# A change to a kernel

A Trainium2 kernel in Tile. Each change is traced through the code before it is run; then its result is given, and at the end why.

## The inputs

From the reference program:

~~~python
D_MODEL = 1024
BATCH = 1
SEQ = 256
DEPTH = 1
N_MIXERS = 3
N_LAYERS_A = len(range(0, DEPTH, N_MIXERS))
N_LAYERS_B = len(range(1, DEPTH, N_MIXERS))
N_LAYERS_C = len(range(2, DEPTH, N_MIXERS))
DEEPNORM_ALPHA = (2.0 * DEPTH) ** 0.25
DEEPNORM_BETA = (8.0 * DEPTH) ** -0.25
LN_EPS = 1e-5
A_HEADS = 8
A_HEAD_DIM = D_MODEL // A_HEADS
MOBA_BLOCK = 256
MOBA_TOPK = 3
MOBA_Q_CHUNK = 16
REL_BUCKETS = 32
REL_MAX_DIST = 128
B_GROUPS = 8
B_WIDTH = 2 * D_MODEL
B_CHUNK = 128
C_HEADS = 4
C_KEY_DIM = D_MODEL // 2
C_VAL_DIM = D_MODEL
C_DK = C_KEY_DIM // C_HEADS
C_DV = C_VAL_DIM // C_HEADS
C_GATE_RANK = 16
C_GATE_NORMALIZER = 16.0
C_CHUNK = 64
C_IN_WIDTH = 2 * C_KEY_DIM + 2 * C_VAL_DIM + C_GATE_RANK
N_EXPERTS = 32
TOP_K = 4
D_EXPERT = D_MODEL
SWIGLU_LIMIT = 7.0
SWIGLU_ALPHA = 1.702
MOE_ROW_BLOCK = 128
kernel_name = "hybrid_moba_gmlp_gla_moe_deepnorm"
_drawn_inputs = setup_inputs
def setup_inputs(seed: int = 0) -> dict:
    key = jax.random.key(seed)
    ks = jax.random.split(key, 23)
    f32 = jnp.float32
    D = D_MODEL
    def nrm(k, shape, scale):
        return jax.random.normal(k, shape, f32) * scale
    return {
        "x": nrm(ks[0], (BATCH, SEQ, D), 1.0),
        "rel_bias": nrm(ks[1], (REL_BUCKETS, A_HEADS), 0.5),
        "a_w_in": nrm(ks[2], (N_LAYERS_A, D, 3 * D), D ** -0.5),
        "a_w_out": nrm(ks[3], (N_LAYERS_A, D, D), D ** -0.5 * DEEPNORM_BETA),
        "b_w_in": nrm(ks[4], (N_LAYERS_B, D, 2 * B_WIDTH), D ** -0.5),
        "b_ln_g": 1.0 + nrm(ks[5], (N_LAYERS_B, B_WIDTH), 0.02),
        "b_ln_b": nrm(ks[6], (N_LAYERS_B, B_WIDTH), 0.02),
        "b_w_s": nrm(ks[7], (N_LAYERS_B, B_GROUPS, B_CHUNK, B_CHUNK), B_CHUNK ** -0.5),
        "b_b_s": 1.0 + nrm(ks[8], (N_LAYERS_B, B_GROUPS, B_CHUNK), 0.02),
        "b_w_out": nrm(ks[9], (N_LAYERS_B, B_WIDTH, D), B_WIDTH ** -0.5 * DEEPNORM_BETA),
        "c_w_in": nrm(ks[10], (N_LAYERS_C, D, C_IN_WIDTH), D ** -0.5),
        "c_w_gk_up": nrm(ks[11], (N_LAYERS_C, C_GATE_RANK, C_KEY_DIM), C_GATE_RANK ** -0.5),
        "c_b_gk": nrm(ks[12], (N_LAYERS_C, C_KEY_DIM), 0.1),
        "c_norm_g": 1.0 + nrm(ks[13], (N_LAYERS_C, C_DV), 0.02),
        "c_w_out": nrm(ks[14], (N_LAYERS_C, C_VAL_DIM, D), C_VAL_DIM ** -0.5 * DEEPNORM_BETA),
        "ln_g": 1.0 + nrm(ks[15], (DEPTH, 2, D), 0.02),
        "ln_b": nrm(ks[16], (DEPTH, 2, D), 0.02),
        "moe_w_router": nrm(ks[17], (DEPTH, D, N_EXPERTS), D ** -0.5),
        "moe_b_router": nrm(ks[18], (DEPTH, N_EXPERTS), 0.01),
        "moe_w_gate_up": nrm(ks[19], (DEPTH, N_EXPERTS, D, 2 * D_EXPERT), D ** -0.5),
        "moe_b_gate_up": nrm(ks[20], (DEPTH, N_EXPERTS, 2 * D_EXPERT), 0.01),
        "moe_w_down": nrm(ks[21], (DEPTH, N_EXPERTS, D_EXPERT, D), D_EXPERT ** -0.5 * DEEPNORM_BETA),
        "moe_b_down": nrm(ks[22], (DEPTH, N_EXPERTS, D), 0.01),
    }
def setup_inputs(seed=0):
    import zlib
    import numpy as np
    out = dict(_drawn_inputs(seed))
    spreads = {}
    factors = {'moe_b_router': 3.173, 'moe_b_gate_up': 8.0, 'moe_b_down': 8.0}
    for name, (base, spread) in spreads.items():
        noise = np.random.default_rng([zlib.crc32(name.encode()), seed]).standard_normal(out[name].shape)
        drawn = base * np.exp(spread * noise) if base else spread * noise
        out[name] = __import__('jax').numpy.asarray(drawn.astype(out[name].dtype))
    for name, factor in factors.items():
        out[name] = (out[name] * factor).astype(out[name].dtype)
    return out
~~~

## The kernel

This version passes the check below.

~~~python
import itertools
import math
from contextlib import ExitStack
import numpy as np
import concourse.bass as bass
import concourse.tile as tile
from concourse import mybir
from concourse._compat import with_exitstack
F32 = mybir.dt.float32
FR = mybir.dt.float32r
BF = mybir.dt.bfloat16
I32 = mybir.dt.int32
U32 = mybir.dt.uint32
AF = mybir.ActivationFunctionType
OP = mybir.AluOpType
AX = mybir.AxisListType
PSUM = bass.MemoryType.PSUM
DRAM = bass.MemoryType.DRAM
S, D, H, DH = 256, 1024, 8, 128
NE, TOPK = 32, 4
KT = D // 128
CAP = 64
OFF = 1000.0
ALPHA = 2.0 ** 0.25
EPS = 1e-5
LIMIT = 7.0
SW_ALPHA = 1.702
NEG = -1.0e30
BIG = 3.0e38
BUCKETS, MAX_DIST = 32, 128
W_SLOTS = 24
CONV = 3
C_ID, C_IOTA, C_E32, C_TRI, C_EV, C_CV, C_PM, C_LN = 0, 128, 256, 288, 416, 512, 608, 609
C_W = C_LN + 4 * KT
def shape_consts():
    c = np.zeros((128, C_LN), np.float32)
    c[:, C_ID:C_ID + 128] = np.eye(128)
    c[:, C_IOTA:C_IOTA + 128] = np.arange(128) % CAP - OFF
    c[:, C_E32:C_E32 + 32] = np.arange(32)
    c[:, C_TRI:C_TRI + 128] = np.triu(np.ones((128, 128)), 1)
    c[:, C_EV:C_EV + 96] = np.tile(np.arange(32), 3)
    c[:, C_CV:C_CV + 96] = np.repeat(CAP * np.arange(1, 4), 32)
    c[:, C_PM] = np.arange(128) % 32
    rel = np.arange(256)
    half = BUCKETS // 2
    nf = np.maximum(rel, 1).astype(np.float32)
    large = half + (np.log(nf / np.float32(half)) / np.float32(math.log(MAX_DIST / half))
                    * np.float32(BUCKETS - half)).astype(np.int32)
    bucket = np.where(rel < half, rel, np.minimum(large, BUCKETS - 1))
    onehot = (np.arange(BUCKETS)[:, None] == bucket[None, :]).astype(np.float32)
    return c, onehot
@with_exitstack
def tile_decoder_layer(ctx: ExitStack, tc, a, out):
    nc = tc.nc
    ctx.enter_context(tc.manual_schedule())
    cst = ctx.enter_context(tc.tile_pool(name="cst", bufs=1))
    wp = ctx.enter_context(tc.tile_pool(name="wp", bufs=W_SLOTS))
    dr = ctx.enter_context(tc.tile_pool(name="dr", bufs=1, space=DRAM))
    def small(name, w, p=128, dt=F32):
        return cst.tile([p, w], dt, name=name)
    c = small("c", C_W)
    posm = cst.tile([128, 2, NE], F32, name="posm")
    gates = cst.tile([128, 2, NE], F32, name="gates")
    om = small("om", 96)
    n_i = small("n_i", 1, dt=I32)
    ones = small("ones", 128)
    eps = small("eps", 1)
    ident = c[:, C_ID:C_ID + 128]
    iotam = c[:, C_IOTA:C_IOTA + 128]
    e32 = c[:, C_E32:C_E32 + 32]
    tri = c[:, C_TRI:C_TRI + 128]
    gbT = c[:, C_LN:C_LN + 4 * KT]
    used = [0]
    w_tiles = {}
    def slot(name, dt=F32):
        used[0] += 1
        assert used[0] <= W_SLOTS
        return wp.tile([128, 2048], dt, name=name, tag="w")
    def free_slots():
        return W_SLOTS - used[0]
    def drop(n=1):
        used[0] -= n
        prefetch()
    def source(key):
        kind, e, k = key
        if kind == "in":
            return a["w_in"][e, :, k * 4:(k + 1) * 4, :]
        if kind == "out":
            return a["w_out"][k * 256:(k + 1) * 256, :].rearrange("(k p) c -> p k c", k=2)
        if kind == "gu":
            return a["w_gu"][e, k * 128:(k + 1) * 128, :].rearrange("(o p) c -> p o c", o=1)
        return a["w_dn"][e, k * 256:(k + 1) * 256, :].rearrange("(k p) c -> p k c", k=2)
    ORDER = [0, 2, 1, 3, 4, 5]
    todo = [("in", b, i) for b in ORDER for i in range(2)] + [("out", 0, j) for j in range(4)]
    for e in range(NE):
        todo += [("gu", e, k) for k in range(KT)] + [("dn", e, j) for j in range(4)]
    todo.reverse()
    reserve = [W_SLOTS]
    def fetch(pieces=1):
        key = todo.pop()
        src = source(key)
        t = slot("w")
        k = src.shape[1]
        for i in range(pieces):
            ks = slice(i * k // pieces, (i + 1) * k // pieces)
            nc.sync.dma_start(t.rearrange("p (k c) -> p k c", k=k)[:, ks], src[:, ks])
        w_tiles[key] = t
    def prefetch():
        while todo and free_slots() > reserve[0]:
            fetch(1 if len(todo) > 1 else 2)
    def take(key):
        return w_tiles[key]
    def done(key):
        w_tiles.pop(key)
        drop()
    def split(key, hi_engine, pieces=2, between=None):
        w = take(key)
        hi, lo = slot("whi", FR), slot("wlo", FR)
        n = 2048 // pieces
        for i in range(pieces):
            s = slice(i * n, (i + 1) * n)
            hi_engine(hi[:, s], w[:, s])
            nc.vector.tensor_tensor(lo[:, s], w[:, s], hi[:, s].bitcast(F32), op=OP.subtract)
            if between:
                between(i)
        w_tiles["hi", key], w_tiles["lo", key] = hi, lo
        done(key)
    def done_split(key):
        done(("hi", key))
        done(("lo", key))
    def act_copy(o, i):
        nc.scalar.copy(o, i)
    HALVES = (slice(0, 512), slice(512, 1024))
    LAST = (slice(512, 768), slice(768, 1024))
    class Stats:
        def __init__(self, pool, tag, parts=2):
            self.st = pool.tile([128, parts, 6], F32, name=f"st_{tag}")
            self.t = pool.tile([128, 8], F32, name=f"rs_{tag}")
            self.mean, self.var, self.sd, self.v, self.u, self.rstd = (self.t[:, i:i + 1] for i in range(6))
        def add(self, i, r):
            nc.vector.bn_stats(self.st[:, i], r)
        def root(self):
            nc.vector.bn_aggr(self.t[:, 0:2], self.st.rearrange("p a b -> p (a b)"))
            nc.scalar.activation(self.sd, self.var, AF.Sqrt, bias=eps)
            nc.vector.tensor_scalar(self.v, self.var, EPS, None, op0=OP.add)
        def finish(self):
            y, u = self.rstd, self.u
            nc.vector.reciprocal(y, self.sd)
            nc.vector.scalar_tensor_tensor(u, y, y, self.v, op0=OP.mult, op1=OP.mult)
            nc.vector.tensor_scalar(u, u, -0.5, 1.5, op0=OP.mult, op1=OP.add)
            nc.vector.tensor_scalar(y, y, u, None, op0=OP.mult)
        def normal(self, r):
            for s in HALVES:
                nc.vector.tensor_scalar(r[:, s], r[:, s], self.mean, self.rstd, op0=OP.subtract, op1=OP.mult)
    hctx = ExitStack()
    hp = hctx.enter_context(tc.tile_pool(name="hp", bufs=1))
    pacc = hctx.enter_context(tc.tile_pool(name="pacc", bufs=4, space=PSUM))
    psc = hctx.enter_context(tc.tile_pool(name="psc", bufs=2, space=PSUM))
    p1 = hctx.enter_context(tc.tile_pool(name="p1", bufs=1, space=PSUM))
    xh, xl = (slot(n, FR).rearrange("p (k s) -> p k s", k=KT) for n in ("xh", "xl"))
    BT, QT, V = (slot(n) for n in ("BT", "QT", "V"))
    x, gb1, V = (t.rearrange("p (t d) -> p t d", t=2) for t in (BT, QT, V))
    BT, QT, KTt = (t.rearrange("p (h s) -> p h s", h=H) for t in (BT, QT, slot("KTt")))
    rb = hp.tile([32, H], F32, name="rb")
    oh = hp.tile([32, 256], F32, name="oh")
    rrow = hp.tile([H, 383], F32, name="rrow")
    router = hp.tile([128, KT + 1, NE], F32, name="router")
    wr, br = router[:, :KT], router[:, KT]
    oh_, ol_ = xh, xl
    xT = slot("xT")
    xT3 = xT.rearrange("p (k s) -> p k s", k=KT)
    key0 = todo.pop()
    w0 = slot("w")
    w_tiles[key0] = w0
    w03 = w0.rearrange("p (k c) -> p k c", k=4)
    X_PARTS = (slice(0, 1), slice(1, 4), slice(4, 8))
    for i in range(4):
        if i < 2:
            nc.sync.dma_start(xT3[:, X_PARTS[i]], a["xT"][:, X_PARTS[i]])
        nc.sync.dma_start(w03[:, i:i + 1], source(key0)[:, i:i + 1])
    nc.sync.dma_start(xT3[:, X_PARTS[2]], a["xT"][:, X_PARTS[2]])
    fetch(2)
    nc.sync.dma_start(rb, a["rel_bias"])
    nc.sync.dma_start(oh, a["onehot"])
    for _ in range(4):
        fetch()
    nc.vector.memset(ones, 1.0)
    nc.vector.memset(eps, EPS)
    warm = p1.tile([128, 512], F32, name="p_tp")
    for i in range(9):
        nc.tensor.matmul(warm[:, :128], ones, ones, start=i == 0, stop=i == 8)
    nc.vector.memset(rrow[:, 0:127], NEG)
    rd = dr.tile([H, 383], F32, name="rd")
    def rel_bias():
        pr = p1.tile([128, 512], F32, name="p_tp")
        nc.tensor.matmul(pr[:H, :256], rb, oh, start=True, stop=True)
        nc.vector.tensor_copy(rrow[:, 127:383], pr[:H, :256])
        nc.sync.dma_start(rd, rrow)
        fetch()
        nc.sync.dma_start(BT, bass.AP(tensor=rd.tensor, offset=rd.offset,
                                      ap=[[1, 128], [383, H], [1, S]]))
        nc.sync.dma_start(c, a["consts"])
        nc.sync.dma_start(router.rearrange("p k e -> p (k e)"), a["router"])
    def split_x(s):
        xhf, xlf = (t.rearrange("p k s -> p (k s)") for t in (xh, xl))
        act_copy(xhf[:, s], xT[:, s])
        nc.vector.tensor_tensor(xlf[:, s], xT[:, s], xhf[:, s].bitcast(F32), op=OP.subtract)
    split_x(slice(0, 256))
    split(key0, act_copy, 4, lambda i: split_x(slice(256 << i, 512 << i)) if i < 2 else None)
    split_x(slice(1024, 2048))
    drop()
    split(("in", ORDER[0], 1), act_copy, 4)
    chunks = [("in", b, i) for b in ORDER for i in range(2)] + [("out", 0, j) for j in range(4)]
    ahead = {k: n for k, n in zip(chunks, chunks[1:])}
    split_done = set(chunks[:2])
    def split_next(key):
        n = ahead.get(key)
        if n and n not in split_done:
            split_done.add(n)
            split(n, act_copy)
    def parts(key, k):
        return tuple(take((p, key)).rearrange("p (k c) -> p k c", k=k) for p in ("hi", "lo"))
    open_ps = {}
    def proj_qk(blk, i):
        key = ("in", blk, i)
        if i == 0:
            banks = [(pacc, "acc")] * 4 if blk != ORDER[1] else [(psc, "sc")] * 2 + [(p1, "p_tp"), (p1, "ov")]
            open_ps[blk] = [pool.tile([128, 512], F32, name=name) for pool, name in banks]
        ps = open_ps[blk]
        wh, wl = parts(key, 4)
        for k in range(4):
            for j in range(4):
                js = slice(j * 128, (j + 1) * 128)
                kk = i * 4 + k
                o = ps[j][:, :S]
                nc.tensor.matmul(o, wh[:, k, js], xh[:, kk, :], start=kk == 0, stop=False)
                nc.tensor.matmul(o, wh[:, k, js], xl[:, kk, :], start=False, stop=False)
                nc.tensor.matmul(o, wl[:, k, js], xh[:, kk, :], start=False, stop=kk == KT - 1)
        done_split(key)
    def evac(blk, dst):
        ps = open_ps[blk]
        if blk < 4:
            h0 = (blk % 2) * 4
            for j in range(4):
                (nc.scalar.copy if j % 2 else nc.vector.tensor_copy)(dst[:, h0 + j, :], ps[j][:, :S])
        else:
            c0 = (blk % 2) * 512
            nc.scalar.copy(V[:, 0, c0:c0 + 512], ps[0])
            nc.vector.tensor_copy(V[:, 1, c0:c0 + 512], ps[1])
    def proj_v(blk, i):
        key = ("in", blk, i)
        if i == 0:
            open_ps[blk] = [pacc.tile([128, 512], F32, name="acc") for _ in range(2)]
        ps = open_ps[blk]
        wh, wl = parts(key, 4)
        for k in range(4):
            for t in range(2):
                ts = slice(t * 128, (t + 1) * 128)
                kk = i * 4 + k
                nc.tensor.matmul(ps[t], xh[:, kk, ts], wh[:, k, :], start=kk == 0, stop=False)
                nc.tensor.matmul(ps[t], xh[:, kk, ts], wl[:, k, :], start=False, stop=False)
                nc.tensor.matmul(ps[t], xl[:, kk, ts], wh[:, k, :], start=False, stop=kk == KT - 1)
        done_split(key)
    P = {}
    SC = DH ** -0.5
    SPANS = ((0, 128), (128, 384))
    def scores(hh):
        ps = psc.tile([128, 512], F32, name="sc")
        nc.tensor.matmul(ps[:, 0:128], QT[:, hh, 0:128], KTt[:, hh, 0:128], start=True, stop=True)
        nc.tensor.matmul(ps[:, 128:384], QT[:, hh, 128:256], KTt[:, hh, :], start=True, stop=True)
        P[hh] = ps
    def softmax(hh):
        ps = P[hh]
        p = hp.tile([128, 384], F32, name="p", bufs=3)
        st = hp.tile([128, 8], F32, name="sst", bufs=3)
        for t, (lo, hi) in enumerate(SPANS):
            nc.vector.scalar_tensor_tensor(p[:, lo:hi], ps[:, lo:hi], SC, BT[:, hh, :hi - lo][:, ::-1],
                                           op0=OP.mult, op1=OP.add)
        for t, (lo, hi) in enumerate(SPANS):
            nc.vector.tensor_reduce(st[:, t:t + 1], p[:, lo:hi], axis=AX.X, op=OP.max, negate=True)
        for t, (lo, hi) in enumerate(SPANS):
            nc.scalar.activation(p[:, lo:hi], p[:, lo:hi], AF.Exp, bias=st[:, t:t + 1],
                                 accum_out=st[:, 2 + t:3 + t])
        P[hh] = p, st
    def softmax_norm(hh):
        p, st = P[hh]
        nc.vector.reciprocal(st[:, 4:6], st[:, 2:4])
        for t, (lo, hi) in enumerate(SPANS):
            nc.vector.tensor_scalar(p[:, lo:hi], p[:, lo:hi], st[:, 4 + t:5 + t], None, op0=OP.mult)
    one_bank = itertools.cycle(("p_tp", "ov"))
    def p_transpose(hh):
        p, st = P.pop(hh)
        ps = p1.tile([128, 512], F32, name=next(one_bank))
        for i in range(3):
            s = slice(i * 128, (i + 1) * 128)
            nc.tensor.transpose(ps[:, s], p[:, s], ident)
        nc.scalar.copy(QT[:, hh, :], ps[:, :256])
        nc.scalar.copy(KTt[:, hh, :128], ps[:, 256:384])
    def pv(hh):
        ps = psc.tile([128, 512], F32, name="sc") if hh % 2 else p1.tile([128, 512], F32, name=next(one_bank))
        d0 = hh * 128
        nc.tensor.matmul(ps[:, 0:256], V[:, 0, d0:d0 + 128], QT[:, hh, :], start=True, stop=False)
        nc.tensor.matmul(ps[:, 128:256], V[:, 1, d0:d0 + 128], KTt[:, hh, :128], start=False, stop=True)
        nc.scalar.copy(oh_[:, hh, :], ps[:, 0:256])
        nc.vector.tensor_tensor(ol_[:, hh, :], ps[:, 0:256], oh_[:, hh, :].bitcast(F32), op=OP.subtract)
    score_at = {4: [0], 5: [1], 6: [2], 7: [3], 8: [4, 5], 9: [6], 10: [7]}
    trans_at = {6: [0], 7: [1], 8: [2], 9: [3], 10: [4, 5], 11: [6, 7]}
    for n in range(12):
        blk, i = ORDER[n // 2], n % 2
        last = n == 11
        if not last:
            split_next(("in", blk, i))
        if n == 1:
            rel_bias()
            reserve[0] = CONV
            prefetch()
        for hh in score_at.get(n - 1, []):
            softmax(hh)
        if last:
            for hh in score_at.get(n - 1, []):
                softmax_norm(hh)
            split_next(("in", blk, i))
        (proj_qk if blk < 4 else proj_v)(blk, i)
        if i == 1:
            evac(blk, QT if blk < 2 else KTt)
        if not last:
            for hh in score_at.get(n - 1, []):
                softmax_norm(hh)
        for hh in score_at.get(n, []):
            scores(hh)
        for hh in trans_at.get(n, []):
            p_transpose(hh)
    nc.gpsimd.dma_start(x, a["x"].rearrange("(t p) d -> p t d", p=128))
    for hh in range(8):
        pv(hh)
    split_next(("out", 0, 0))
    reserve[0] = 3
    drop(2)
    nc.gpsimd.dma_start(gb1[:, 0, :], a["ln_g"][0:1, :].to_broadcast([128, D]))
    nc.gpsimd.dma_start(gb1[:, 1, :], a["ln_b"][0:1, :].to_broadcast([128, D]))
    M = small("M", 2 * NE).rearrange("p (t e) -> p t e", t=2)
    lg = small("lg", 2 * (NE + 4)).rearrange("p (t e) -> p t e", t=2)
    nc.vector.memset(lg[:, :, NE:], BIG)
    m8 = small("m8", 16).rearrange("p (t e) -> p t e", t=2)
    nc.scalar.preload_act_table(AF.Sqrt)
    stats = [Stats(hp, f"a{t}", 2 + t) for t in range(2)]
    o_ps = {t: [(s, pacc.tile([128, 512], F32, name="acc")[:, :s.stop - s.start]) for s in HALVES[:2 - t] + LAST[:t]]
            for t in range(2)}
    o_ps[1].append((LAST[1], p1.tile([128, 512], F32, name="p_tp")[:, :256]))
    def out_part(j, t, cbs):
        wo = parts(("out", 0, j), 2)
        ts = slice(t * 128, (t + 1) * 128)
        for q in range(2):
            hh = 2 * j + q
            wh, wl = (w[:, q] for w in wo)
            for s, ps in (o_ps[t][cb] for cb in cbs):
                nc.tensor.matmul(ps, oh_[:, hh, ts], wh[:, s], start=hh == 0, stop=False)
                nc.tensor.matmul(ps, oh_[:, hh, ts], wl[:, s], start=False, stop=False)
            for s, ps in (o_ps[t][cb] for cb in cbs):
                nc.tensor.matmul(ps, ol_[:, hh, ts], wh[:, s], start=False, stop=hh == H - 1)
    def residual(t, cb):
        s, ps = o_ps[t][cb]
        rc = h[:, t, s]
        nc.vector.scalar_tensor_tensor(rc, x[:, t, s], ALPHA, ps, op0=OP.mult, op1=OP.add)
        stats[t].add(cb, rc)
    def norm_T(t, matmuls=None):
        pts = [psc.tile([128, 512], F32, name="sc") for _ in range(2)]
        for kk in range(KT):
            nc.tensor.transpose(pts[kk // 4][:, kk % 4 * 128:(kk % 4 + 1) * 128], h[:, t, kk * 128:(kk + 1) * 128],
                                ident)
        if matmuls:
            matmuls()
        for q in range(2):
            for k in range(4):
                kk = q * 4 + k
                o, i = hT[:, kk, t * 128:(t + 1) * 128], pts[q][:, k * 128:(k + 1) * 128]
                g, b = gbT[:, kk:kk + 1], gbT[:, KT + kk:KT + kk + 1]
                if t == 1 and q:
                    nc.vector.tensor_scalar(o, i, g, b, op0=OP.mult, op1=OP.add)
                else:
                    nc.scalar.activation(o, i, AF.Identity, scale=g, bias=b)
    def gain(t):
        for s in HALVES:
            nc.gpsimd.tensor_tensor(h[:, t, s], h[:, t, s], gb1[:, 0, s], op=OP.mult)
            nc.gpsimd.tensor_tensor(h[:, t, s], h[:, t, s], gb1[:, 1, s], op=OP.add)
    for j in range(2):
        split_next(("out", 0, j))
        if j == 1:
            split_next(("out", 0, 2))
            reserve[0] = 0
        for t in range(2):
            out_part(j, t, range(2 + t))
        if j == 0:
            for p in ("hi", "lo"):
                w_tiles.pop((p, ("out", 0, j)))
            used[0] -= 2
            h, hT = slot("h").rearrange("p (t d) -> p t d", t=2), slot("hT").rearrange("p (k s) -> p k s", k=KT)
        else:
            done_split(("out", 0, j))
    out_part(2, 0, (0, 1))
    out_part(3, 0, (0,))
    residual(0, 0)
    out_part(3, 0, (1,))
    residual(0, 1)
    stats[0].root()
    stats[0].finish()
    stats[0].normal(h[:, 0])
    out_part(2, 1, (0, 1, 2))
    done_split(("out", 0, 2))
    out_part(3, 1, (0,))
    residual(1, 0)
    norm_T(0)
    gain(0)
    out_part(3, 1, (1,))
    residual(1, 1)
    out_part(3, 1, (2,))
    used[0] -= 2
    biases, first = slot("biases"), slot("first")
    bgu, bdn, gT = biases[:NE], biases[NE:2 * NE, :D], biases[NE:2 * NE, D:D + S]
    nc.sync.dma_start(bgu, a["b_gu"])
    nc.sync.dma_start(bdn, a["b_dn"])
    bgu = bgu.rearrange("p (q c) -> p q c", q=4)
    done_split(("out", 0, 3))
    residual(1, 2)
    drop()
    stats[1].root()
    stats[1].finish()
    stats[1].normal(h[:, 1])
    lg_ps = [p1.tile([128, 512], F32, name=n) for n in ("ov", "p_tp")]
    def logits(t):
        for k in range(KT):
            nc.tensor.matmul(lg_ps[t][:, :NE], hT[:, k, t * 128:(t + 1) * 128], wr[:, k, :],
                             start=k == 0, stop=k == KT - 1)
    def top_experts(t):
        g, rest = lg[:, t], hp.tile([128, NE + 4], F32, name="rest")
        nc.vector.tensor_tensor(g[:, :NE], lg_ps[t][:, :NE], br, op=OP.add)
        nc.vector.max(m8[:, t], g)
        nc.vector.match_replace(rest, m8[:, t], g, -BIG)
        nc.vector.tensor_tensor(M[:, t], g[:, :NE], rest[:, :NE], op=OP.not_equal)
    def positions(t):
        pp = p1.tile([128, 512], F32, name="ov")
        for i in range(t + 1):
            nc.tensor.matmul(pp[:, :NE], (tri if i == t else ones), M[:, i], start=i == 0, stop=i == t)
        return pp
    def read_positions(t, pp):
        nc.vector.scalar_tensor_tensor(posm[:, t], M[:, t], -OFF, pp[:, :NE], op0=OP.mult, op1=OP.add)
    def pair_onehots(e, OH, t):
        shape = [128, t.stop - t.start, 2, CAP]
        io = iotam[:, None, :].rearrange("p o (s c) -> p o s c", s=2).to_broadcast(shape)
        po = posm[:, t, e:e + 2][:, :, :, None].to_broadcast(shape)
        nc.vector.tensor_tensor(OH[:, t], io, po, op=OP.is_equal)
    def first_gather(t, between=None):
        for q in range(2):
            if q and between:
                between()
            ps = pacc.tile([128, 512], F32, name="acc")
            for k in range(4):
                kk = q * 4 + k
                nc.tensor.matmul(ps[:, k * 128:(k + 1) * 128], h[:, t, kk * 128:(kk + 1) * 128],
                                 OH[:, t].rearrange("p s c -> p (s c)"), start=True, stop=True)
            d, ps = xg[:, q * 4:q * 4 + 4, :], ps.rearrange("p (k c) -> p k c", k=4)
            if t == 0:
                nc.scalar.copy(d, ps)
            else:
                nc.vector.tensor_tensor(d, d, ps, op=OP.add)
    def gate_weights(t):
        E = small(f"E{t}", NE)
        zs = small(f"zs{t}", 4)
        nc.vector.tensor_scalar(zs[:, 0:1], m8[:, t, 4:5], -1.0, None, op0=OP.mult)
        nc.scalar.activation(E, lg[:, t, :NE], AF.Exp, bias=zs[:, 0:1])
        nc.vector.scalar_tensor_tensor(E, E, 1.0, M[:, t], op0=OP.mult, op1=OP.mult,
                                       accum_out=zs[:, 1:2])
        nc.vector.reciprocal(zs[:, 2:3], zs[:, 1:2])
        nc.vector.tensor_scalar(gates[:, t], E, zs[:, 2:3], None, op0=OP.mult)
    OH = first[:, :256].rearrange("p (t s c) -> p t s c", t=2, s=2)
    xg = first[:, 512:1536].rearrange("p (k c) -> p k c", k=KT)
    logits(0)
    top_experts(0)
    pp = []
    norm_T(1, lambda: pp.append(positions(0)))
    gain(1)
    logits(1)
    read_positions(0, pp[0])
    pair_onehots(0, OH, slice(0, 1))
    top_experts(1)
    drop()
    first_gather(0, lambda: read_positions(1, positions(1)))
    pair_onehots(0, OH, slice(1, 2))
    first_gather(1)
    hctx.close()
    drop()
    mp = ctx.enter_context(tc.tile_pool(name="mp", bufs=1, reuse_waits="tile"))
    pm = ctx.enter_context(tc.tile_pool(name="pm", bufs=1, space=PSUM, reuse_waits="tile"))
    def tp_tile():
        return pm.tile([128, 512], F32, name="tp", bufs=3)
    def pair_gates(e, OH):
        Gd = mp.tile([128, 2, 2, 2, CAP], F32, name="Gd")
        for s in range(2):
            gb = gates[:, :, e + s:e + s + 1].to_broadcast([128, 2, CAP])
            for cb in range(2):
                nc.vector.tensor_tensor(Gd[:, cb, :, s ^ cb, :], OH[:, :, s, :], gb, op=OP.mult)
        return Gd
    def pair_gather(OH):
        xg = mp.tile([128, KT, 2 * CAP], F32, name="xg")
        def quarter(q):
            ps = tp_tile()
            for k in range(4):
                kk = q * 4 + k
                for t in range(2):
                    nc.tensor.matmul(ps[:, k * 128:(k + 1) * 128], h[:, t, kk * 128:(kk + 1) * 128],
                                     OH[:, t].rearrange("p s c -> p (s c)"), start=t == 0, stop=t == 1)
            nc.scalar.copy(xg[:, q * 4:q * 4 + 4, :], ps.rearrange("p (k c) -> p k c", k=4))
        return xg, quarter
    def stage1(xg, chunk, onehot_e, after):
        hgu = [pm.tile([128, 512], F32, name=n) for n in ("hg", "hu")]
        for i in range(2):
            for s in range(2):
                nc.tensor.matmul(hgu[i][s * 64:(s + 1) * 64], onehot_e, bgu[:, 2 * i + s, :],
                                 start=True, stop=False)
        for k in range(KT):
            w = chunk(k)
            for i in range(2):
                for s in range(2):
                    q = 2 * i + s
                    nc.tensor.matmul(hgu[i][s * 64:(s + 1) * 64], xg(k), w[:, q * 512:(q + 1) * 512],
                                     start=False, stop=k == KT - 1)
            after(k)
        return hgu
    def swiglu(hgu):
        g7, sg, u7 = act3
        nc.vector.tensor_scalar(g7, hgu[0], LIMIT, None, op0=OP.min)
        nc.scalar.activation(sg, g7, AF.Sigmoid, scale=SW_ALPHA)
        nc.vector.tensor_scalar(u7, hgu[1], LIMIT, -LIMIT, op0=OP.min, op1=OP.max)
        nc.vector.tensor_tensor(g7, g7, sg, op=OP.mult)
        nc.vector.scalar_tensor_tensor(u7, u7, 1.0, g7, op0=OP.add, op1=OP.mult)
        return u7
    def act_T(act):
        ps = tp_tile()
        for j in range(4):
            nc.tensor.transpose(ps[:, j * 128:(j + 1) * 128], act[:, j * 128:(j + 1) * 128], ident)
        nc.scalar.copy(aT, ps.rearrange("p (j s c) -> p j s c", j=4, s=2))
    def stage2(aT, chunk, swap, Y, after, apart=False):
        banks = [pm.tile([128, 512], F32, name=n) for n in (("yp", "hg") if apart else ("yp",))]
        y_ps = [banks[s * apart][s * 64:(s + 1) * 64] for s in range(2)]
        for j in range(4):
            w = chunk(j).rearrange("p (k c) -> p k c", k=2)
            for k in range(2):
                kk = 2 * j + k
                for s in range(2):
                    nc.tensor.matmul(y_ps[s], aT[:, kk % 4, kk // 4, :],
                                     w[:, k, HALVES[s ^ swap]], start=kk == 0, stop=kk == KT - 1)
            after(j)
        for s, copy in enumerate((nc.scalar.copy, nc.vector.tensor_copy if apart else nc.scalar.copy)):
            copy(Y[s * 64:(s + 1) * 64, s ^ swap, :], y_ps[s])
    def pair_slots_T(Gd, GT=None):
        ps = tp_tile()
        for cb in range(2):
            for t in range(2):
                i = 2 * cb + t
                nc.tensor.transpose(ps[:, i * 128:(i + 1) * 128],
                                    Gd[:, cb, t].rearrange("p s c -> p (s c)"), ident)
        if GT is None:
            GT = mp.tile([128, 2, 2, 128], F32, name="GT")
        nc.scalar.copy(GT, ps.rearrange("p (b t c) -> p b t c", b=2, t=2))
        return GT
    def add_acc(t, cb, po):
        d = acc[:, t, HALVES[cb]]
        nc.vector.tensor_tensor(d, po, d, op=OP.add)
    def pair_scatter(GT, Y, t):
        for cb in range(2):
            po = pm.tile([128, 512], F32, name="o", bufs=2)
            nc.tensor.matmul(po, GT[:, cb, t, :], Y[:, cb, :], start=True, stop=True)
            add_acc(t, cb, po)
    def start_acc():
        ps = tp_tile()
        for t in range(2):
            nc.tensor.matmul(ps[NE:2 * NE, t * 128:(t + 1) * 128], gates[:, t], ident, start=True, stop=True)
        nc.scalar.copy(gT, ps[NE:2 * NE, :256])
        for t in range(2):
            for cs in HALVES:
                po = pm.tile([128, 512], F32, name="o", bufs=2)
                nc.tensor.matmul(po, gT[:, t * 128:(t + 1) * 128], bdn[:, cs], start=True, stop=True)
                nc.vector.scalar_tensor_tensor(acc[:, t, cs], h[:, t, cs], ALPHA, po,
                                               op0=OP.mult, op1=OP.add)
    def overflow_list():
        cn = tp_tile()
        for t in range(2):
            nc.tensor.matmul(cn[:, :NE], ones, M[:, t], start=t == 0, stop=t == 1)
        cnt = small("cnt", NE)
        nc.scalar.copy(cnt, cn[:, :NE])
        fl = small("fl", 96)
        one96 = small("one96", 96)
        nc.vector.memset(one96, 1.0)
        nc.vector.tensor_tensor(fl.rearrange("p (k e) -> p k e", k=3),
                                cnt[:, None, :].to_broadcast([128, 3, NE]),
                                c[:, C_CV:C_CV + 96].rearrange("p (k e) -> p k e", k=3), op=OP.is_gt)
        nc.vector.tensor_tensor_scan(om, one96, fl, 0.0, op0=OP.mult, op1=OP.add)
        nc.vector.tensor_copy(n_i, om[:, 95:96])
        nc.vector.tensor_tensor(om, om, fl, op=OP.mult)
    def spread_gain(parts):
        pss = []
        for i in parts:
            pss.append(tp_tile())
            for k in range(4):
                kk = 4 * i + k
                nc.tensor.matmul(pss[-1][:, k * 128:(k + 1) * 128], ones, diagonals[:, kk * 128:(kk + 1) * 128],
                                 start=True, stop=True)
        for i, ps in zip(parts, pss):
            nc.scalar.copy(gb2[:, i * 512:(i + 1) * 512], ps)
    def more_blocks():
        bufs = itertools.cycle([slot("lw") for _ in range(4)])
        spare = slot("spare")
        Y2 = spare[:, :1024].rearrange("p (b c) -> p b c", b=2)
        GT2 = spare[:, 1024:1536].rearrange("p (b t c) -> p b t c", b=2, t=2)
        itn = small("itn", 1)
        nc.vector.memset(itn, 1.0)
        n_reg = nc.values_load(n_i[0:1, 0:1], min_val=0, max_val=15,
                               skip_runtime_bounds_check_because="1024 choices fill at most 15 further blocks")
        with tc.For_i(0, n_reg, 1):
            ev = mp.tile([128, 96], F32, name="ev")
            ec = mp.tile([128, 2], F32, name="ec")
            for i, col in enumerate((C_EV, C_CV)):
                nc.vector.scalar_tensor_tensor(ev, om, itn, c[:, col:col + 96], op0=OP.is_equal, op1=OP.mult,
                                               accum_out=ec[:, i:i + 1])
            nc.vector.tensor_scalar(itn, itn, 1.0, None, op0=OP.add)
            ei = mp.tile([128, 1], I32, name="ei")
            nc.vector.tensor_copy(ei, ec[:, 0:1])
            e_reg = nc.values_load(ei[0:1, 0:1], engines=[mybir.EngineType.SP], min_val=0, max_val=NE - 1,
                                   skip_runtime_bounds_check_because="a sum of one expert's number at most")
            one_e = mp.tile([128, NE], F32, name="one_e")
            nc.vector.tensor_scalar(one_e, e32, ec[:, 0:1], None, op0=OP.is_equal)
            pg = mp.tile([128, 4], F32, name="pg")
            scr = mp.tile([128, NE], F32, name="scr")
            for t in range(2):
                nc.vector.scalar_tensor_tensor(scr, posm[:, t], 1.0, one_e, op0=OP.mult, op1=OP.mult,
                                               accum_out=pg[:, t:t + 1])
                nc.vector.scalar_tensor_tensor(scr, gates[:, t], 1.0, one_e, op0=OP.mult, op1=OP.mult,
                                               accum_out=pg[:, 2 + t:3 + t])
            nc.vector.tensor_scalar(pg[:, 0:2], pg[:, 0:2], ec[:, 1:2], None, op0=OP.subtract)
            sel_e = mp.tile([NE, 1], F32, name="sel_e")
            nc.vector.tensor_scalar(sel_e, c[:NE, C_PM:C_PM + 1], ec[:NE, 0:1], None, op0=OP.is_equal)
            OH = mp.tile([128, 2, 2, CAP], F32, name="OH")
            Gd = mp.tile([128, 2, 2, 2, CAP], F32, name="Gd")
            for t in range(2):
                for s in range(2):
                    nc.vector.tensor_scalar(OH[:, t, s], iotam[:, :CAP], pg[:, t:t + 1], None, op0=OP.is_equal)
                    for cb in range(2):
                        nc.vector.tensor_scalar(Gd[:, cb, t, s], iotam[:, :CAP], pg[:, t:t + 1], pg[:, 2 + t:3 + t],
                                                op0=OP.is_equal, op1=OP.mult)
            xg, quarter = pair_gather(OH)
            quarter(0)
            quarter(1)
            def load(key_src, k):
                t = next(bufs)
                nc.sync.dma_start(t.rearrange("p (k c) -> p k c", k=k), key_src)
                return t
            def gu_chunk(k):
                return load(a["w_gu"][bass.ds(e_reg, 1), k * 128:(k + 1) * 128, :].rearrange("o p c -> p o c"), 1)
            def dn_chunk(j):
                return load(a["w_dn"][bass.ds(e_reg, 1), j * 256:(j + 1) * 256, :]
                            .rearrange("o (k p) c -> p (o k) c", k=2), 2)
            hgu = stage1(lambda k: xg[:, k, :CAP], gu_chunk, sel_e.to_broadcast([NE, CAP]), lambda k: None)
            act = swiglu(hgu)
            GT = pair_slots_T(Gd, GT2)
            act_T(act)
            stage2(aT, dn_chunk, 0, Y2, lambda j: None)
            for t in range(2):
                for cb in range(2):
                    po = pm.tile([128, 512], F32, name="o", bufs=2)
                    q = slice(cb * 64, (cb + 1) * 64)
                    nc.tensor.matmul(po, GT[q, cb, t, :], Y2[q, cb, :], start=True, stop=True)
                    add_acc(t, cb, po)
    for t in range(2):
        gate_weights(t)
    nc.scalar.preload_act_table(AF.Sigmoid)
    Gd = pair_gates(0, OH)
    GT = Y = acc = None
    reserve[0] = 3
    for p in range(NE // 2):
        ahead_pair = p + 1 < NE // 2
        Y_old = Y
        for s in range(2):
            e = 2 * p + s
            look_ahead = ahead_pair and s == (p > 0)
            hgu = stage1(lambda k: xg[:, k, s * CAP:(s + 1) * CAP], lambda k: take(("gu", e, k)),
                         ident[:NE, e:e + 1].to_broadcast([NE, CAP]), lambda k: done(("gu", e, k)))
            if look_ahead:
                OH = mp.tile([128, 2, 2, CAP], F32, name="OH")
                pair_onehots(2 * p + 2, OH, slice(0, 2))
            if e == 0:
                acts = slot("acts")
                act3 = [acts[:, i * 512:(i + 1) * 512] for i in range(3)]
                aT = acts[:, 1536:].rearrange("p (j s c) -> p j s c", j=4, s=2)
                Ys = slot("Ys").rearrange("p (i b c) -> p i b c", i=2, b=2)
                reserve[0] = 1
            elif e == 1:
                acc = slot("acc").rearrange("p (t d) -> p t d", t=2)
                reserve[0] = 0
            act = swiglu(hgu)
            Y = Ys[:, p % 2]
            if GT is not None:
                pair_scatter(GT, Y_old, s)
            elif e == 1:
                start_acc()
                drop()
            if e == 2:
                overflow_list()
            if look_ahead:
                xg_next, quarter = pair_gather(OH)
                quarter(0)
                if not s:
                    quarter(1)
            act_T(act)
            if s:
                GT = pair_slots_T(Gd)
                if ahead_pair:
                    if look_ahead:
                        quarter(1)
                    xg = xg_next
                    Gd = pair_gates(e + 1, OH)
            if e == NE - 2:
                gb2, diagonals = slot("gb2"), slot("diagonals")
                for kk in range(2 * KT):
                    nc.vector.tensor_scalar(diagonals[:, kk * 128:(kk + 1) * 128], ident,
                                            gbT[:, 2 * KT + kk:2 * KT + kk + 1], None, op0=OP.mult)
                spread_gain(range(3))
            stage2(aT, lambda j: take(("dn", e, j)), s, Y, lambda j: done(("dn", e, j)), apart=e == NE - 1)
    spread_gain(range(3, 4))
    more_blocks()
    nc.scalar.preload_act_table(AF.Sqrt)
    sm = [mp.tile([128, 8], F32, name=f"sm{t}") for t in range(2)]
    sq = slot("sq")[:, :D]
    def mean_neg(t):
        for cb in range(2):
            po = pm.tile([128, 512], F32, name="o", bufs=2)
            nc.tensor.matmul(po, GT[:, cb, t, :], Y[:, cb, :], start=True, stop=True)
            d = acc[:, t, HALVES[cb]]
            nc.vector.scalar_tensor_tensor(d, po, 1.0, d, op0=OP.mult, op1=OP.add,
                                           accum_out=sm[t][:, cb:cb + 1])
        nc.vector.tensor_scalar(sm[t][:, 2:3], sm[t][:, 0:1], sm[t][:, 1:2], -1.0 / D, op0=OP.add, op1=OP.mult)
    def variance(t):
        nc.scalar.activation(sq, acc[:, t], AF.Square, bias=sm[t][:, 2:3], accum_out=sm[t][:, 3:4])
        nc.scalar.activation(sm[t][:, 4:5], sm[t][:, 3:4], AF.Sqrt, scale=1.0 / D, bias=eps)
    def centre(t, s, on_vector=False):
        d, m, g = acc[:, t, s], sm[t][:, 2:3], gb2[:, :D][:, s]
        if on_vector:
            nc.vector.scalar_tensor_tensor(d, d, m, g, op0=OP.add, op1=OP.mult)
        else:
            nc.scalar.activation(d, d, AF.Identity, bias=m)
            nc.gpsimd.tensor_tensor(d, d, g, op=OP.mult)
    def inverse_root(t):
        ss, sd, v, y, u = (sm[t][:, i:i + 1] for i in range(3, 8))
        nc.vector.tensor_scalar(v, ss, 1.0 / D, EPS, op0=OP.mult, op1=OP.add)
        nc.vector.reciprocal(y, sd)
        nc.vector.scalar_tensor_tensor(u, y, y, v, op0=OP.mult, op1=OP.mult)
        nc.vector.tensor_scalar(u, u, -0.5, 1.5, op0=OP.mult, op1=OP.add)
        nc.vector.tensor_scalar(y, y, u, None, op0=OP.mult)
    def finish(t, s):
        o = h[:, t, s]
        nc.vector.scalar_tensor_tensor(o, acc[:, t, s], sm[t][:, 6:7], gb2[:, D:][:, s],
                                       op0=OP.mult, op1=OP.add)
        nc.sync.dma_start(out[t * 128:(t + 1) * 128, s], o)
    lo, hi = HALVES
    mean_neg(0)
    variance(0)
    centre(0, hi)
    mean_neg(1)
    variance(1)
    centre(1, lo)
    centre(0, lo, on_vector=True)
    inverse_root(0)
    finish(0, lo)
    finish(0, hi)
    centre(1, hi, on_vector=True)
    inverse_root(1)
    finish(1, hi)
    finish(1, lo)
def kernel(**inputs):
    import concourse.bacc as bacc
    from concourse.bass_utils import run_bass_kernel_spmd
    def arr(name):
        return np.asarray(inputs[name])
    x = arr("x")[0]
    consts, onehot = shape_consts()
    w_in = arr("a_w_in")[0].reshape(KT, 128, 6, 512).transpose(2, 1, 0, 3)
    arrays = {
        "x": x,
        "xT": x.T.reshape(KT, 128, S).transpose(1, 0, 2),
        "rel_bias": arr("rel_bias"),
        "w_in": w_in,
        "w_out": arr("a_w_out")[0],
        "ln_g": arr("ln_g")[0],
        "ln_b": arr("ln_b")[0],
        "router": np.concatenate([arr("moe_w_router")[0].reshape(KT, 128, NE).transpose(1, 0, 2).reshape(128, -1),
                                  np.broadcast_to(arr("moe_b_router"), (128, NE))], axis=1),
        "w_gu": arr("moe_w_gate_up")[0],
        "b_gu": arr("moe_b_gate_up")[0],
        "w_dn": arr("moe_w_down")[0],
        "b_dn": arr("moe_b_down")[0],
        "consts": np.concatenate([consts] + [arr(n)[0, i].reshape(KT, 128).T
                                             for i in range(2) for n in ("ln_g", "ln_b")], axis=1),
        "onehot": onehot,
    }
    arrays = {f"in_{k}": np.ascontiguousarray(v) for k, v in arrays.items()}
    nc = bacc.Bacc("TRN2", target_bir_lowering=False, num_devices=1)
    aps = {k[3:]: nc.dram_tensor(k, v.shape, mybir.dt.from_np(v.dtype), kind="ExternalInput").ap()
           for k, v in arrays.items()}
    out = nc.dram_tensor("out_0", (S, D), F32, kind="ExternalOutput").ap()
    with tile.TileContext(nc) as tc:
        tile_decoder_layer(tc, aps, out)
    res = run_bass_kernel_spmd(nc, [arrays], core_ids=[0])
    return res.results[0]["out_0"].reshape(1, S, D)
~~~

## The check

Each version is built for the chip and then run in the instruction-level simulator with its race detector on. The run must end, and the outputs must be finite and agree with the reference within bounds. A version can fail by a data race, a semaphore race, a deadlock, NaN or inf, wrong values, a read of memory that it has not written, or a refusal by the build. The simulator fills memory that was never written with NaN and refuses most reads of bytes that still belong to an earlier tile. Tile gives a tile its slot at its first write; tiles of one tag take their slots in the order in which the code first writes them, while other ready work may be reordered; a deadlock over slots is found when the kernel is built.

## Change 1, to the kernel above

~~~diff
--- before.py
+++ after.py
@@ -605,6 +605,8 @@
                 kk = 4 * i + k
                 nc.tensor.matmul(pss[-1][:, k * 128:(k + 1) * 128], ones, diagonals[:, kk * 128:(kk + 1) * 128],
                                  start=True, stop=True)
+        return pss
+    def take_gain(parts, pss):
         for i, ps in zip(parts, pss):
             nc.scalar.copy(gb2[:, i * 512:(i + 1) * 512], ps)
     def more_blocks():
@@ -723,10 +725,11 @@
                 for kk in range(2 * KT):
                     nc.vector.tensor_scalar(diagonals[:, kk * 128:(kk + 1) * 128], ident,
                                             gbT[:, 2 * KT + kk:2 * KT + kk + 1], None, op0=OP.mult)
-                spread_gain(range(3))
+                take_gain(range(3), spread_gain(range(3)))
             stage2(aT, lambda j: take(("dn", e, j)), s, Y, lambda j: done(("dn", e, j)), apart=e == NE - 1)
-    spread_gain(range(3, 4))
+    last_gain = spread_gain([3])
     more_blocks()
+    take_gain([3], last_gain)
     nc.scalar.preload_act_table(AF.Sqrt)
     sm = [mp.tile([128, 8], F32, name=f"sm{t}") for t in range(2)]
     sq = slot("sq")[:, :D]
~~~

### Trace

1. Hunks in order.
   - Hunk 1 cuts `spread_gain` in two. The matmul half now ends in `return pss`, and the copy half becomes `take_gain(parts, pss)`, which writes `gb2[:, i * 512:(i + 1) * 512]`.
   - Hunk 2, at `e == NE - 2`, calls `take_gain(range(3), spread_gain(range(3)))`: tag `tp` of pool `pm`, three banks.
   - Hunk 3 issues `last_gain = spread_gain([3])` before `more_blocks()` and `take_gain([3], last_gain)` after it. One `tp` bank now lives across the dynamic loop, and the write of `gb2[:, 1536:2048]` moves past it.

2. Early call. Parts 0, 1, 2 take three `tp_tile()` results, each filled by four 128-column matmuls (4 × 128 = 512 fp32, one bank), and then three `nc.scalar.copy` calls follow. The argument is evaluated before the callee's body, so the instruction order matches the old text. `zip(range(3), pss)` pairs 0, 1, 2 with the right tiles.

3. Late call. `parts` is `[3]`, so `kk` runs 12, 13, 14, 15 and reads `diagonals[:, 1536:2048]`. All 16 blocks were written by the loop `for kk in range(2 * KT)` at `e == 30`. `ones` is never rewritten. Each matmul has `start=True, stop=True` on its own columns, so the bank is fully written before its read.

4. PSUM space. `tp` has 3 banks, `hg`, `hu` and `yp` one each, `o` two: 8 banks, unchanged. No new tag or buffer appears.

5. Does the held bank starve `tp` inside the loop? The body first-writes four `tp` tiles: `quarter(0)`, `quarter(1)`, `pair_slots_T(Gd, GT2)`, `act_T(act)`. `last_gain` keeps one bank, say T0, leaving T1 and T2. Quarter 0 takes T1 and its copy to `xg` frees it; quarter 1 takes T2 and its copy frees it. `pair_slots_T` takes T1 after the first copy, and `act_T` takes T2 after the second. Each tile's only reader is an `nc.scalar.copy` issued before the next tile that needs the bank. Two banks suffice.

6. That assumes any free slot can be used. Under strict rotation the third body tile would land on T0 and wait for a copy that follows the loop. The tag `w` settles this: `h`, `hT` and `biases` stay live there to the last experts while 32 × 12 chunks pass through 24 slots. Strict rotation would collide with those held tiles, so slots come from a free pool and T0 is skipped.

7. In-order queues through one trip. PE: eight matmuls per quarter for both quarters, stage 1, Gd transposes, act transposes, stage 2, four scatter matmuls into `o`. ACT: two `xg` copies, sigmoid, `GT2` copy, `aT` copy, two `Y2` copies. Stage 1 needs both `xg` copies, which need only quarter matmuls; the transposes need copies already earlier on ACT. No edge points to `take_gain`. Later trips repeat this with T1 and T2 free again, and with zero trips the copy simply follows the earlier matmuls.

8. Can a tile be written before the loop and read after it? `GT`, `Y`, `gb2` and `acc` already cross it: `mean_neg` reads `GT[:, cb, t, :]` afterwards. `last_gain` is the same kind of crossing, in PSUM. Its bank is written by nothing in the body, since `o`, `yp`, `hg`, `hu` and the other two `tp` slots are separate banks. The Trainium skill's PSUM page makes a collision a matter of the same bank and quadrant; the late ACT read has its bank to itself.

9. Is `gb2` read too early? `centre` reads `gb2[:, :D]`, parts 0 and 1. `finish(t, lo)` reads `gb2[:, 1024:1536]`, part 2; `finish(t, hi)` reads `gb2[:, 1536:2048]`, part 3. All come after `take_gain([3], last_gain)` in the code, and the tracked write by ACT precedes the DVE read. The loop body never touches `gb2`.

10. Slots of tag `w`. `diagonals` has its last read before the loop, as before. `gb2` is live past the loop in either version, so the four `lw` tiles, `spare` and `sq` meet the same occupancy. After the loop no `tp` tile is requested.

11. Forecast: a pass. The riskiest new access is the `last_gain` bank held across a body that wants four `tp` tiles; it is closed by the `nc.scalar.copy` ending each of them, which makes two slots enough. What remains is some unprinted allocator restriction on loops.

Verdict before the run: it passes the check (chance of passing: 88 in 100).

### Result

The version deadlocked.

~~~text
DeadlockException: Deadlock detected!
Tile tp_5087 (needed by I-5039, BassTileLoopBlock from kernel.py::621) is waiting for a slot of tag 'tp' (without tag= or offset=, a tile's tag is its name) of pool 'pm' (bufs=3); only 1 of that tag's slots is held (by tp_5020), but this control-flow block can't start until as many are free as its body uses.
If the tiles on a line above must be live at the same time, raise bufs= for their tag or give some of them another tag.
  line 812, in kernel: with tile.TileContext(nc) as tc:
~~~

## Trying a fix

The message says that the loop block, I-5039, waits on tag `tp` of pool `pm` (bufs=3); tp_5020 holds one slot, and the block starts only when as many are free as its body uses. tp_5020 is likely `last_gain`, filled by `spread_gain([3])` before `more_blocks()` and read by `take_gain([3], last_gain)` after it. The body writes four `tp` tiles, so it likely asks for all 3 slots; 2 are free. The release waits on a copy behind the loop, and the loop waits on the release. Hunk 3 set this off. With the loop body as it is, a repair must leave no `tp` tile open across the loop. All eight banks belong to tags that the body uses, so a spare tag has no room. Issuing the matmuls after `more_blocks()` keeps the split and the late copy.

~~~diff
--- before.py
+++ after.py
@@ -728,6 +728,6 @@
                 take_gain(range(3), spread_gain(range(3)))
             stage2(aT, lambda j: take(("dn", e, j)), s, Y, lambda j: done(("dn", e, j)), apart=e == NE - 1)
+    more_blocks()
     last_gain = spread_gain([3])
-    more_blocks()
     take_gain([3], last_gain)
     nc.scalar.preload_act_table(AF.Sqrt)
~~~

No `tp` tile is then open when the loop starts, so its 3 slots can all be free. The new cost is that `diagonals` stays live across the loop in tag `w`. With `h`, `acc`, `acts`, `Ys`, `gb2` and `biases` that is 7 of 24 slots, against 5 for `lw` and `spare`, so there is room. `mean_neg` already takes a body tag's bank after the loop, and part 3 is still written before `finish` reads it. The risk is small. Chance of passing: 93 in 100.

The patched version passed the check.

The run confirms that, for the check, the fault goes when part 3's matmuls follow `more_blocks()`; the patched version was not run on a chip. The holder tp_5020 is therefore `last_gain`, the only `tp` tile whose last read stood behind the loop. Two free slots were too few and three were enough, so the body is counted at three. What the try calls hunk 3 is the end of the second of two hunks. The patch cures the fault. It gives up issuing those matmuls before the loop, and keeps the late copy. The split stays in the text, but each `take_gain` now directly follows its `spread_gain`, so it no longer separates anything. `diagonals` now stays live across the loop.

## Why change 1 failed

The message gives the rule that decides the case: a control-flow block starts only when as many slots of a tag are free as its body uses. Here the body is counted at all three slots of `tp`, and `last_gain` left two.

In the first kernel, `spread_gain(range(3, 4))` ended with its own copy before `more_blocks()`, so no `tp` tile crossed the loop.

On a chip. The build stops while the instructions are being ordered, so no program exists and nothing reaches a chip.

The trace in hindsight. Step 5 went wrong: "Two banks suffice." It asked whether the four body tiles could share T1 and T2 one after another. It assumed that slots are claimed tile by tile inside the loop, but the block needs its body's slots free before it starts. Step 7's "No edge points to `take_gain`" fails with it: the edge runs from the block's entry to the slot's release. Step 11 repeats the error where it says that two slots are enough.

Step 6 argued free pool against rotation, which does not decide the case. It also named a wrong tile: `hT` is last read in `logits(1)`, before the expert loop, while `h` and `biases` do stay live. Step 1 counts three hunks where the change has two; nothing rests on that.

Step 8's comparison was false. `GT`, `Y`, `acc` and `gb2` do cross the loop, but they leave the body the slots it needs. The body is given `GT2`, so it takes nothing under the tag of `GT`. The other three have tag `w`, under which the body first writes the four `lw` tiles and `spare`; that tag has 24 slots, enough for all of them. In the patched version `diagonals` crosses the loop under the same tag, and the run passed.

Part of the warning was in the code: `tp_tile` has `bufs=3`, and the body makes four calls of it. The rule that a block waits for all the slots of its body comes from the message.

To carry over. When a change keeps a tile live across a control-flow block, such as a dynamic loop, check whether the body of the block allocates from the same tag. As many slots of that tag as the body uses for the tiles that it first writes must be free before the block starts. When fewer are free, reuse of the remaining slots within the body does not help.
